# A change to a kernel

A Trainium2 kernel in raw Bass. Each change is traced through the code before it is run; then its result is given, and at the end why.

## The inputs

From the reference program:

~~~python
D_MODEL = 1024
BATCH = 1
SEQ = 256
DEPTH = 4
DEC_BATCH = 8
DEC_SEQ = 1
PAST_LEN = 1024
PAGE_SIZE = 128
N_MIXERS = 3
PLE_DIM = 256
D_FF = 4 * D_MODEL
NORM_EPS = 1e-6
CONV_W = 4
SSD_EXPAND = 2
SSD_D_INNER = SSD_EXPAND * D_MODEL
SSD_HEAD_DIM = 64
SSD_HEADS = SSD_D_INNER // SSD_HEAD_DIM
SSD_GROUPS = 8
SSD_STATE = 128
SSD_CONV_DIM = SSD_D_INNER + 2 * SSD_GROUPS * SSD_STATE
SSD_IN_DIM = SSD_D_INNER + SSD_CONV_DIM + SSD_HEADS
SSD_CHUNK = 128
MOBA_HEADS = 8
MOBA_HEAD_DIM = D_MODEL // MOBA_HEADS
MOBA_BLOCK = 256
MOBA_TOPK = 3
MOBA_QBLOCK = 8
LRU_WIDTH = D_MODEL
LRU_BLOCKS = 8
LRU_BLOCK_W = LRU_WIDTH // LRU_BLOCKS
LRU_C = 8.0
N_SSD_LAYERS = (DEPTH + 2) // 3
N_MOBA_LAYERS = (DEPTH + 1) // 3
N_LRU_LAYERS = DEPTH // 3
N_PAGES = PAST_LEN // PAGE_SIZE
N_POOL_PAGES = (DEC_BATCH * N_PAGES * 5) // 4
kernel_name = 'ssd_moba_rglru_hybrid_step'
~~~

The reference program's inputs, by name, type and shape:

~~~text
x_prompt: float32 [1, 256, 1024]
x_sample: float32 [8, 1, 1024]
state_ssd_conv: float32 [2, 8, 3, 4096]
state_ssd: float32 [2, 8, 32, 64, 128]
cache_k: float32 [1, 80, 128, 8, 128]
cache_v: float32 [1, 80, 128, 8, 128]
page_table: int32 [8, 8]
state_lru_conv: float32 [1, 8, 3, 1024]
state_lru: float32 [1, 8, 1024]
p_prompt: float32 [4, 1, 256, 256]
p_sample: float32 [4, 8, 1, 256]
norm_mix: float32 [4, 1024]
norm_mlp: float32 [4, 1024]
norm_ple: float32 [4, 1024]
norm_final: float32 [1024]
ssd_w_in: float32 [2, 1024, 6176]
ssd_conv_w: float32 [2, 4, 4096]
ssd_conv_b: float32 [2, 4096]
ssd_dt_bias: float32 [2, 32]
ssd_a_log: float32 [2, 32]
ssd_d: float32 [2, 32]
ssd_norm: float32 [2, 2048]
ssd_w_out: float32 [2, 2048, 1024]
moba_w_qkv: float32 [1, 1024, 3072]
moba_w_o: float32 [1, 1024, 1024]
lru_w_in: float32 [1, 1024, 2048]
lru_conv_w: float32 [1, 4, 1024]
lru_conv_b: float32 [1, 1024]
lru_w_a: float32 [1, 8, 128, 128]
lru_b_a: float32 [1, 8, 128]
lru_w_x: float32 [1, 8, 128, 128]
lru_b_x: float32 [1, 8, 128]
lru_lambda: float32 [1, 1024]
lru_w_out: float32 [1, 1024, 1024]
mlp_w_up: float32 [4, 1024, 4096]
mlp_w_down: float32 [4, 4096, 1024]
ple_w_proj: float32 [4, 256, 1024]
ple_w_gate: float32 [4, 1024, 1024]
~~~

## The kernel

This version passes the check below. Parts that the changes do not touch are left out, as marked.

~~~python
from contextlib import ExitStack
import concourse.bass as bass
from concourse import mybir
F32 = mybir.dt.float32
F32R = mybir.dt.float32r
I32 = mybir.dt.int32
ALU = mybir.AluOpType
ACT = mybir.ActivationFunctionType
AX = mybir.AxisListType.X
ds = bass.ds
P = 128
D = 1024
KT = D // P
SEQ = 256
NB = 8
T = SEQ + NB
# ... lines 17 to 19 left out
LAST = CW - 1 + NB
CHUNK = 256
CONVD = 4096
CT = CONVD // P
XT = 16
HEADS = 32
GROUPS = 8
PLE = 256
MH = 8
PAGES = 8
PGX = 4
# ... lines 31 to 34 left out
TILE_B = T * 4
# ... lines 36 to 52 left out
def build_trunk(nc, t_in, t_out):
# ... lines 54 to 56 left out
    with ctx:
        def sb(name, shape, dt=F32):
            return ctx.enter_context(nc.sbuf_tensor(name, shape, dt))
        def sem(name):
            return ctx.enter_context(nc.semaphore(name))
# ... lines 62 to 70 left out
        ident = sb("ident", [P, P])
        ones = sb("ones", [P, P])
        zeros = sb("zeros", [P, 64])
# ... lines 74 to 87 left out
        ptab = sb("ptab", [1, NB * PAGES], I32)
        base = (nc.sbuf_base + 31) // 32 * 32
        arena_bytes = (nc.sbuf_usable_end - base) // 32 * 32
        ctx.enter_context(nc.sbuf_tensor("arena", [P, arena_bytes // 4 - 8], F32))
        def at(name, shape, off, dt=F32):
            n = 4
            for x in shape[1:]:
                n *= x
            assert off % 32 == 0 and off + n <= arena_bytes - 32, (name, off, n, arena_bytes)
            return nc.alloc_sbuf_tensor_at(name, shape, dt, offset=base + off)
        x0 = 2 * XT * TILE_B + XT * TILE_B + 2 * 18944 + 2 * 2144
        x1 = x0 + 3 * KT * TILE_B
        def row(off, items):
            got = {}
            for name, shape, *dt in items:
                n = 4
                for x in shape[1:]:
                    n *= x
                n = (n + 31) // 32 * 32
                if off < x1 and off + n > x0:
                    off = x1
                got[name] = at(name, shape, off, *dt)
                off += n
            return got, off
        xg = at("xg", [P, KT, T], x0)
        xH = at("xH", [P, KT, T], x0 + KT * TILE_B, F32R)
        xL = at("xL", [P, KT, T], x0 + 2 * KT * TILE_B, F32R)
        A0, _ = row(0, [("xrow", [P, 2, D]), ("xrow8", [NB, D]), ("rowA", [104, P]), ("rowB", [96, P]),
                        ("rowC", [P, P]), ("rowD", [P, P]), ("rowE", [64, P])])
        Z, o1 = row(0, [("zs", [P, XT, T]), ("xbc", [P, CT, T])])
        grp, o2 = row(o1, [(f"{n}{b}", s) for b in range(2) for n, s in (
            ("stg", [P, 3, SEQ]), ("sel", [HEADS, 4, P]), ("cbm", [P, 3 * P]), ("xd", [P, 2, 4, 64]),
            ("xde", [P, 2, 4, 64]), ("btm", [P, 2, P]), ("seg", [P, 4, 3 * P]), ("stout", [P, 2, P]))])
        assert o2 + 2 * 2144 == x0
        stt = at("stt", [P, NB, XT * P], x1 - NB * XT * P * 4)
        stx = [stt[:, NB - 1 - n, :].rearrange("p (i c) -> p i c", i=XT) for n in range(NB)]
        bcr, _ = row(2 * XT * TILE_B, [("bcH", [NB, 2 * D], F32R), ("bcL", [NB, 2 * D], F32R)])
        otm, _ = row(XT * TILE_B, [(f"out{b}", [P, XT, P]) for b in range(2)])
        cst, _ = row(o1, [("cst", [NB * 3, CONVD])])
        orow, _ = row(0, [("orow", [LAST, CONVD])])
        cprod, _ = row(o1 + 16384, [("cprod", [P, CT, NB, 3])])
        ysp, o4 = row(o1, [("yH", [P, XT, T], F32R), ("yL", [P, XT, T], F32R)])
        ysq, _ = row(XT * TILE_B, [("ysq", [P, XT, T])])
        gnb, _ = row(2 * XT * TILE_B, [("grs", [GROUPS, T])])
        S, o5 = row(max(o2, o4), [("T0", [P, 2, 268]), ("T1", [P, 2, 268]), ("rawlast", [P, CT, LAST]),
                                     ("spre", [P, CT, NB])])
        cstT, _ = row(o5, [("stT", [P, CT, NB * 3])])
        hv2, _ = row(o5, [("acum", [HEADS, SEQ]), ("vals", [HEADS, 17]), ("hv", [P, XT, 17]),
                          ("tm", [P, 6, HEADS]), ("xdts", [P, XT, NB]), ("ys", [P, XT, NB]),
                          ("ysb0", [P, XT]), ("ysb1", [P, XT]), ("selS0", [NB, P], F32R), ("selS1", [NB, P], F32R), ("bvec", [HEADS, 2])])
        hv3, _ = row(o5 - 4 * CT * NB, [("dx", [P, XT, NB])])
        hv_, _ = row(o1 + 33024, [("wdt", [P, KT, HEADS]), ("R", [HEADS, XT, 17]), ("dt", [HEADS, T]), ("dA", [HEADS, T])])
        dte_, _ = row(o1 + 22784, [("dte", [HEADS, SEQ])])
        xth, _ = row(o1 + 24576, [(f"xth{b}", [P, 4, T]) for b in range(2)])
        spl, _ = row(o1 + 16384, [(f"sp{k}", [HEADS, T]) for k in range(6)])
        M, m1 = row(0, [("qkv", [P, 3 * MH, T]), ("att", [P, KT, T]), ("rowS", [NB, 3, D])])
        pg, m2 = row(m1, [(f"pg{j}", [P, MH, P]) for j in range(PAGES)])
# ... lines 145 to 158 stand in the diff
                        ("hs", [P, KT, T]), ("a2", [P, KT, T]), ("lcst", [NB * 3, D]), ("lst", [NB, D]), ("lstT", [P, KT, NB * 3]),
                        ("lh0", [P, KT, NB]), ("lspre", [P, KT, NB]), ("lrow", [LAST, D]), ("hrow", [9, D]),
                        ("lpr", [P, KT, NB, 3])])
        ml, m0 = row(0, [("aH", [P, 32, T], F32R), ("aL", [P, 32, T], F32R)])
        pin, m0b = row(m0, [("pH", [P, KT, T], F32R), ("pL", [P, KT, T], F32R)])
        mrl, _ = row(m0, [(f"{n}{b}", [P, 2, T]) for b in range(2) for n in ("rl", "ac")])
        mpl, _ = row(m0b, [("wp", [P, 2, D]), ("prow", [P, 2, PLE]), ("prow8", [NB, PLE]),
                     ("pT", [P, 2, T]), ("t1", [P, 2, T])])
        ml.update(mrl)
        ml.update(mpl)
        aH, aL = ml["aH"], ml["aL"]
        ao, _ = row(0, [("oH", [P, KT, T], F32R), ("oL", [P, KT, T], F32R)])
        lo_, _ = row(2 * KT * TILE_B + KT * 268 * 4, [("oH", [P, KT, T], F32R)])
        lo2, _ = row(4 * KT * TILE_B + KT * 268 * 4, [("oL", [P, KT, T], F32R)])
        fin, _ = row(0, [("yfin", [P, KT, T]), ("yrow", [P, 2, D]), ("yrow8", [NB, D])])
        G = [ctx.enter_context(nc.psum_tensor(f"G{p}", [P, 2, 512], F32)) for p in range(2)]
        A = [ctx.enter_context(nc.psum_tensor(f"A{p}", [P, 2, 512], F32)) for p in range(2)]
        bank = [A[0][:, 0, :], A[0][:, 1, :], A[1][:, 0, :], A[1][:, 1, :],
                G[0][:, 0, :], G[0][:, 1, :], G[1][:, 0, :], G[1][:, 1, :]]
        kv_bank, score_bank, pt_bank, out_bank = bank[4:8]
# ... lines 179 to 208 left out
        s_yz, s_ysq, s_gv, s_gs, s_yn, s_yh, s_mixh, s_mixl = (
            sem("s_yz"), sem("s_ysq"), sem("s_gv"), sem("s_gs"), sem("s_yn"), sem("s_yh"), sem("s_mixh"), sem("s_mixl"))
# ... lines 211 to 216 left out
        s_mpT, s_mpt, s_mo, s_moe = sem("s_mpT"), sem("s_mpt"), sem("s_mo"), sem("s_moe")
        s_kst = [sem(f"s_kst{b}") for b in range(2)]
        s_tab = sem("s_tab")
        s_pg = [sem(f"s_pg{j}") for j in range(PAGES)]
        s_px = [sem(f"s_px{k}") for k in range(PGX)]
# ... lines 222 to 225 left out
        s_att, s_pr = sem("s_att"), sem("s_pr")
        s_vd, s_vo, s_vt = sem("s_vd"), sem("s_vo"), sem("s_vt")
# ... lines 228 to 261 left out
        def skewed(eng, n, front, back, mid=lambda g, b: None):
# ... lines 263 to 284 left out
        def _(sp):
            def loads(st, first=0, last=None):
                w = weights(st)
                def body(it):
                    for u in range(unroll_of(st)):
# ... lines 290 to 293 left out
                        if st["kq"] == 1:
                            cols, kq = r * CHUNK, 0
                        else:
                            cols, kq = (it * (unroll_of(st) // st["kq"]) + u // st["kq"]) * CHUNK, u % st["kq"]
# ... lines 298 to 307 left out
            for i in range(DEPTH):
# ... lines 309 to 338 left out
                elif i == 1:
# ... lines 340 to 346 left out
                    for hh in range(MH):
                        b = hh % 2
                        sp.wait_ge(s_msc, hh + 1)
                        sp.dma_start(kp[hh], mh[f"kvt{b}"][:, 0:2]).then_inc(s_kst[b], 16)
                        sp.dma_start(vp[hh], mh[f"kvt{b}"][:, 2:4]).then_inc(s_kst[b], 16)
# ... lines 352 to 365 left out
                if i == 1:
                    for b in range(2):
                        sp.wait_ge(s_kst[b], 32 * MH // 2)
# ... lines 369 to 377 left out
        def _(pe):
            mm = nc.tensor.matmul
            def tr(out, in_, k):
                return nc.tensor.transpose(out, in_, ident[0:k, 0:k])
            def norm_sum(n):
                pe.wait_ge(s_ssq, n + 1)
                mm(bank[0][:, 0:T], ones[:], ssq[:, 0, :], start=True, stop=False)
                mm(bank[0][:, 0:T], ones[:], ssq[:, 1, :], start=False, stop=True).then_inc(s_var, 1)
# ... lines 386 to 429 left out
            tr(bank[2][:, 256:320], A0["rowE"][:], 64).then_inc(s_tp0, 1)
            pe.wait_ge(s_init, 1)
            def ssd(i, q):
                def conv_state(it, u):
                    if is_first(it) and u == 1:
                        pe.wait_ge(s_wdt, 16 * (q + 1))
                        for k in range(KT):
                            t_ = mm(bank[1][0:HEADS, 0:T], hv_["wdt"][:, k, :], xg[:, k, :], start=(k == 0), stop=(k == KT - 1))
                        t_.then_inc(s_dtp, 1)
# ... lines 439 to 441 left out
                    for k in range(CT):
                        t_ = tr(bank[2 + k // 16][:, (k % 16) * 24:(k % 16 + 1) * 24],
                                cst["cst"][:, k * P:(k + 1) * P], 24)
                    t_.then_inc(s_cT, 1)
# ... lines 446 to 455 left out
                def front(g, b):
                    pe.wait_ge(s_stg, g + 1 + GROUPS * q)
                    if not (isinstance(g, int) and g == 0):
                        pe.wait_ge(s_xd, g + GROUPS * q)
                    else:
                        pe.wait_ge(s_dt7, q + 1)
                    stg = grp[f"stg{b}"]
                    for c in range(2):
                        for t in range(2):
                            tr(bank[0][:, (2 * c + t) * P:(2 * c + t + 1) * P], stg[:, t, c * P:(c + 1) * P], P)
                        tr(bank[1][:, c * P:(c + 1) * P], stg[:, 2, c * P:(c + 1) * P], P)
                    xc = Z["xbc"]
                    cg = xc[:, ds(g + 24, 1), 0:SEQ].rearrange("p o t -> p (o t)")
                    mm(bank[2][:, 0:SEQ], stg[:, 2, 0:P], cg, start=True, stop=True)
                    mm(bank[2][:, SEQ:3 * P], stg[:, 2, P:SEQ],
                       xc[:, ds(g + 24, 1), P:SEQ].rearrange("p o t -> p (o t)"), start=True, stop=True).then_inc(s_tp, 1)
                    pe.wait_ge(s_sel, g + 1 + GROUPS * q)
                    if not (isinstance(g, int) and g == 0):
                        pe.wait_ge(s_seg, g + GROUPS * q)
                    for r in range(4):
                        t_ = mm(G[0][:, r // 2, (r % 2) * SEQ:(r % 2 + 1) * SEQ], grp[f"sel{b}"][:, r, :], hv2["acum"][:],
                                start=True, stop=True)
                    t_.then_inc(s_ar, 1)
                def back(g, b):
                    pe.wait_ge(s_M, g + 1 + GROUPS * q)
                    pe.wait_ge(s_M2, g + 1 + GROUPS * q)
                    pe.wait_ge(s_xde, g + 1 + GROUPS * q)
                    if not (isinstance(g, int) and g == 0):
                        pe.wait_ge(s_yev, g + GROUPS * q)
                    w, xd, xde = grp[f"seg{b}"], grp[f"xd{b}"], grp[f"xde{b}"]
                    for r in range(4):
                        o = G[1][64 * (r % 2):64 * (r % 2) + 64, r // 2, 0:SEQ]
                        mm(o, xd[:, 0, r, :], w[:, r, 0:SEQ], start=True, stop=False)
                        mm(G[1][64 * (r % 2):64 * (r % 2) + 64, r // 2, P:SEQ], xd[:, 1, r, :], w[:, r, SEQ:3 * P],
                           start=False, stop=True)
                    for t in range(2):
                        for c in range(2):
                            t_ = mm(G[1][:, t, SEQ:3 * P], xde[:, c, 2 * t:2 * t + 2, :].rearrange("s r p -> s (r p)"),
                                    grp[f"btm{b}"][:, c, :], start=(c == 0), stop=(c == 1), skip_group_check=True)
                    t_.then_inc(s_back, 1)
                skewed(nc.tensor, GROUPS, front, back)
                pe.wait_ge(s_yev, GROUPS * (q + 1))
                for k in range(16):
                    t_ = tr(bank[k // 4][0:NB, (k % 4) * P:(k % 4 + 1) * P], Z["xbc"][:, XT + k, SEQ:T], P)
                t_.then_inc(s_brT, 1)
                pe.wait_ge(s_brE, q + 1)
                with nc.tensor.Fori(0, NB // 2) as it:
                    for b in range(2):
                        pe.wait_ge(s_ssel, it * 2 + (b + 1 + NB * q))
                        pe.wait_ge(s_ot, it * 2 + (b + (NB + 2) * q + 1))
                        for c in range(4):
                            if c == 2:
                                pe.wait_ge(s_bcf, it * 2 + (b + (NB + 2) * q + 1))
                            mm(bank[4 * b + c], hv2[f"selS{b}"][:], bcr["bcH"][:, c * 512:(c + 1) * 512], start=True, stop=False)
                            t_ = mm(bank[4 * b + c], hv2[f"selS{b}"][:], bcr["bcL"][:, c * 512:(c + 1) * 512],
                                    start=False, stop=True)
                            if c == 1:
                                t_.then_inc(s_bb, 1)
                        t_.then_inc(s_bc, 1)
                for g in range(GROUPS):
                    pe.wait_ge(s_yss, GROUPS * q + g + 1)
                    t_ = mm(bank[0][0:GROUPS, 0:T], gsel[:, g, :], ysq["ysq"][:, 2 * g, :], start=(g == 0), stop=(g == GROUPS - 1))
                t_.then_inc(s_gv, 1)
                pe.wait_ge(s_grow, q + 1)
                pe.wait_ge(s_gs, q + 1)
                for g in range(GROUPS):
                    if g >= 4:
                        pe.wait_ge(s_yn, GROUPS * q + g - 3)
                    mm(bank[g % 4][:, 0:T], grow[:, g * P:(g + 1) * P], gnb["grs"][:], start=True, stop=True).then_inc(s_gb, 1)
                def conv_rows(it, u):
# ... lines 526 to 529 left out
                    for k in range(16):
                        t_ = tr(bank[k // 4][0:LAST, (k % 4) * P:(k % 4 + 1) * P], S["rawlast"][:, 16 * (u - 1) + k, :], P)
                        if k % 4 == 3:
                            t_.then_inc(s_orT, 1)
                project(stage[i, "ssd_out"], ysp["yH"], ysp["yL"], after=conv_rows, pairs=mix_count(i) - GROUPS)
            def moba():
                project(stage[1, "qkv"], xH, xL, norm=3)
                qkv, S_ = M["qkv"], slice(SEQ, T)
                pe.wait_ge(s_ev, stage[1, "qkv"]["c0"] + 12)
                for j, dst in enumerate((A[0], A[1], G[0])):
                    for hh in range(MH):
                        t_ = tr(dst[0:NB, hh // 4, (hh % 4) * P:(hh % 4 + 1) * P], qkv[:, 8 * j + hh, S_], P)
                    t_.then_inc(s_rowT, 1)
                for n in range(NB):
                    if n < 2:
                        pe.wait_ge(s_row, n + 1)
                    else:
                        pe.wait_ge(s_kd, PAGES * (n - 1))
                    for c in range(2):
                        t_ = mm(A[n % 2][:, c, :], ident[0:NB, n:n + 1].to_broadcast([NB, P]),
                                M["rowS"][:, 0, c * 512:(c + 1) * 512], start=True, stop=True)
                    t_.then_inc(s_qbc, 1)
                pe.wait_ge(s_kall, 1)
                for j in range(PAGES):
                    tr(A[0][0:64, j // 4, (j % 4) * P:(j % 4 + 1) * P], ms["sS"][:, j, :], P)
                mm(bank[3][0:64, 0:1], ms["qk"][:].rearrange("p b h -> p (b h)"), ones[:, 0:1],
                   start=True, stop=True).then_inc(s_sT, 1)
                pe.wait_ge(s_sP, 1)
                for j in range(PAGES):
                    tr(bank[2][:, j * 64:(j + 1) * 64], ms["sR"][:, j * P:(j + 1) * P], 64)
                mm(bank[3][:, 0:64], ones[0:64, :], ms["dg"][:], start=True, stop=True).then_inc(s_sPT, 1)
                def front(hh):
                    if hh == 0:
                        pe.wait_ge(s_row, 3)
                    else:
                        pe.wait_ge(s_msc, hh)
                    for j in range(4):
# ... lines 567 to 622 stand in the diff
                def states(it, u):
                    if not (is_first(it) and u == 3):
                        return
                    pe.wait_ge(s_lld, 16 * 4)
                    for k in range(KT):
                        tr(bank[2][:, k * 24:(k + 1) * 24], L["lcst"][:, k * P:(k + 1) * P], 24)
                    for k in range(KT):
                        t_ = tr(bank[2][:, 192 + k * 8:200 + k * 8], L["lst"][:, k * P:(k + 1) * P], 8)
                    t_.then_inc(s_lT, 1)
                def gates(n):
# ... lines 633 to 637 left out
                    mm(A[n % 2][:, 0, 0:T], L["wax"][:, n, :], L["xc"][:, n, :], start=True, stop=True)
                    mm(A[n % 2][:, 1, 0:T], L["wax"][:, 8 + n, :], L["xc"][:, n, :], start=True, stop=True).then_inc(s_lg, 1)
# ... lines 640 to 647 left out
                def rows(it, u):
# ... lines 649 to 651 left out
                    for k in range(KT):
                        tr(A[0][0:LAST, k // 4, (k % 4) * P:(k % 4 + 1) * P], L["XR"][:, k, 256:256 + LAST], P)
                    for k in range(KT):
                        t_ = tr(A[1][0:9, k // 4, (k % 4) * P:(k % 4 + 1) * P], L["hs"][:, k, 255:T], P)
                    t_.then_inc(s_loT, 1)
                pe.wait_ge(s_mixl, mix_count(2))
                project(stage[2, "lru_out"], lo_["oH"], lo2["oL"], after=rows)
            def mlp_ple(i):
# ... lines 660 to 662 left out
                for k in range(2):
                    for c in range(2):
                        tr(A[0][:, k, c * P:(c + 1) * P], ml["prow"][:, c, k * P:(k + 1) * P], P)
                    t_ = tr(A[0][:, k, SEQ:T], ml["prow8"][:, k * P:(k + 1) * P], NB)
                t_.then_inc(s_pT, 1)
# ... lines 668 to 672 left out
                def proj(u):
# ... lines 674 to 677 left out
                    for m in range(2):
                        for k in range(2):
                            t_ = mm(A[(u + 1) % 2][:, m, 0:T], ml["wp"][:, k, (2 * u + m) * P:(2 * u + m + 1) * P],
                                    ml["pT"][:, k, :], start=(k == 0), stop=(k == 1))
                    t_.then_inc(s_pj, 1)
# ... lines 683 to 689 left out
            for i in range(DEPTH):
                if i in SSD_LAYERS:
                    ssd(i, i // 3)
                elif i == 1:
# ... lines 694 to 699 left out
            for k in range(KT):
                pe.wait_ge(s_fin, k + 1)
                for c in range(2):
                    tr(G[c][:, k // 4, (k % 4) * P:(k % 4 + 1) * P], fin["yfin"][:, k, c * P:(c + 1) * P], P)
                t_ = tr(A[1][0:NB, k // 4, (k % 4) * P:(k % 4 + 1) * P], fin["yfin"][:, k, SEQ:T], P)
            t_.then_inc(s_finT, 1)
        @block.scalar
        def _(act):
            fn = nc.scalar.activation
            def split(st, it, u):
# ... lines 710 to 716 left out
                fn(whi[u % 2][:], raw[(u + 2) % 4][:], ACT.Copy).then_inc(s_hi, 1)
# ... lines 718 to 731 left out
            def high(n, r):
# ... lines 733 to 735 left out
                fn(split_input(n)[0][:, ds(r * 2, 2), :], xg[:, ds(r * 2, 2), :], ACT.Copy).then_inc(s_xh, 1)
# ... lines 737 to 772 left out
            for u in range(2):
                act.wait_ge(s_raw[u], 16)
                fn(whi[u][:], raw[u][:], ACT.Copy).then_inc(s_hi, 1)
            for r in range(4):
                high(0, r)
            def ssd(i, q):
                xbc, zs, seq = Z["xbc"], Z["zs"], slice(0, SEQ)
                c0 = stage[i, "xbc"]["c0"]
                def tap(r, u):
# ... lines 782 to 787 left out
                    fn(S["rawlast"][:, ds(r * 2, 2), :], S[f"T{u % 2}"][:, :, SEQ:SEQ + LAST], ACT.Copy).then_inc(s_last, 1)
# ... lines 789 to 818 left out
                def stage_in(g, b):
# ... lines 820 to 822 left out
                    fn(grp[f"stg{b}"][:, 0:2, :], xbc[:, ds(g * 2, 2), seq], ACT.Copy)
                    fn(grp[f"stg{b}"][:, 2, :], xbc[:, ds(g + XT, 1), seq].rearrange("p o t -> p (o t)"), ACT.Copy).then_inc(s_stg, 1)
                    fn(grp[f"sel{b}"][:], ident[0:HEADS, ds(g * 4, 4)].unsqueeze(2).to_broadcast([HEADS, 4, P]), ACT.Copy).then_inc(s_sel, 1)
# ... lines 826 to 841 left out
                for a in range(2):
                    fn(bcr["bcH"][:, a * D:(a + 1) * D], A[a][0:NB].rearrange("b a n -> b (a n)"), ACT.Copy).then_inc(s_brH, 1)
                def decayed(n):
                    for t in range(XT):
                        blk = stt[:, ds(n * -1 + (NB - 1), 1), t * P:(t + 1) * P].rearrange("p o n -> p (o n)")
                        f = fn(blk, blk, ACT.Copy, scale=hv2["hv"][:, t, ds(n + 8, 1)])
# ... lines 848 to 860 left out
                with nc.scalar.Fori(0, GROUPS) as g:
                    act.wait_ge(s_yn, g + (GROUPS * q + 1))
                    fn(ysp["yH"][:, ds(g * 2, 2), :], zs[:, ds(g * 2, 2), :], ACT.Copy).then_inc(s_yh, 1)
                def conv_rows(it, u):
                    if is_first(it) and u in (1, 2):
                        for k in range(4):
                            act.wait_ge(s_orT, 8 * q + 4 * (u - 1) + k + 1)
                            half = slice((4 * u + k - 4) * 512, (4 * u + k - 3) * 512)
                            fn(orow["orow"][:, half], bank[k][0:LAST, :], ACT.Copy).then_inc(s_orE, 1)
                splits_out(stage[i, "ssd_out"], 3 * i + 1, after=conv_rows)
            def moba():
                splits(stage[1, "qkv"], norm=3)
                for j, src in enumerate((A[0], A[1], G[0])):
                    act.wait_ge(s_rowT, j + 1)
                    fn(M["rowS"][:, j, :], src[0:NB].rearrange("b a n -> b (a n)"), ACT.Copy).then_inc(s_row, 1)
                with nc.scalar.Fori(0, NB // 2) as it:
                    for b in range(2):
                        for j in range(PAGES):
                            act.wait_ge(s_km, it * 16 + (8 * b + j + 1))
                            for hh in range(4):
                                f = fn(pg[f"pg{j}"][:, hh, :], pg[f"pg{j}"][:, hh, :], ACT.Copy, accum_out=ms[f"sq{b}"][:, j, hh:hh + 1])
                            f.then_inc(s_ka, 1)
                act.wait_ge(s_sR, 1)
                fn(ms["sR"][:, 0:1025], ms["sR"][:, 0:1025], ACT.Exp, scale=SCALE, bias=ms["gsc"][:, 2:3],
                   accum_out=ms["gsc"][:, 3:4]).then_inc(s_sE, 1)
                def weigh(hh):
                    act.wait_ge(s_msc, hh + 1)
                    b = hh % 2
                    sc, nm, rs = mh[f"sc{b}"], mh[f"nm{b}"], mh[f"rs{b}"]
                    fn(sc[:, 0:P], sc[:, 0:P], ACT.Exp, scale=SCALE, bias=nm[:, 0:1], accum_out=rs[:, 0:1])
                    fn(sc[:, P:3 * P], sc[:, P:3 * P], ACT.Exp, scale=SCALE, bias=nm[:, 1:2], accum_out=rs[:, 1:2]).then_inc(s_mex, 1)
                def turned(hh):
                    act.wait_ge(s_mpT, hh + 1)
                    if hh >= 2:
# ... lines 895 to 915 stand in the diff
                XR, xc, thr, la = L["XR"], L["xc"], L["thr"], L["la"]
                def gate_tanh(k):
                    act.wait_ge(s_lg, k + 1)
                    fn(thr[:, k, :], A[k % 2][:, 0, 0:T], ACT.Tanh, scale=0.5, bias=lsp["bah"][:, k:k + 1])
                    fn(L["thi"][:, k, :], A[k % 2][:, 1, 0:T], ACT.Tanh, scale=0.5, bias=lsp["bxh"][:, k:k + 1]).then_inc(s_lth, 1)
                for u in range(4):
                    split(st, 0, u)
                    if u == 0:
                        root(6)
                    if u:
                        act.wait_ge(s_lgl, u)
                        fn(L["a2"][:, 2 * u - 2:2 * u, :], L["a2"][:, 2 * u - 2:2 * u, :], ACT.Tanh, scale=GELU_A).then_inc(s_lgt, 1)
                halves = (slice(0, 4), slice(4, 8))
# ... lines 929 to 950 left out
                for n, s4 in enumerate(halves):
                    act.wait_ge(s_lv, n + 1)
                    fn(thr[:, s4], thr[:, s4], ACT.Sqrt).then_inc(s_lsq, 1)
                for n, s4 in enumerate(halves):
                    act.wait_ge(s_ly, n + 1)
                    fn(lo_["oH"][:, s4], xc[:, s4], ACT.Copy).then_inc(s_mixh, 1)
                split(st, 1, 3)
                def rows(it, u):
# ... lines 959 to 961 left out
                    fn(L["lrow"][:], A[0][0:LAST].rearrange("p a n -> p (a n)"), ACT.Copy).then_inc(s_loE, 1)
                    fn(L["hrow"][:], A[1][0:9].rearrange("p a n -> p (a n)"), ACT.Copy).then_inc(s_loE, 1)
# ... lines 964 to 1000 left out
            for i in range(DEPTH):
                if i in SSD_LAYERS:
                    ssd(i, i // 3)
                elif i == 1:
# ... lines 1005 to 1011 left out
            fn(fin["yrow8"][:], A[1][0:NB].rearrange("p a b -> p (a b)"), ACT.Copy).then_inc(s_finE, 1)
        @block.gpsimd
        def _(pool):
# ... lines 1015 to 1048 left out
            def ssd(i, q):
# ... lines 1050 to 1073 left out
                def group(g, b):
# ... lines 1075 to 1083 left out
                    gp.tensor_tensor(seg, seg, grp[f"cbm{b}"][:].unsqueeze(1).to_broadcast([P, 4 - DH, 3 * P]), ALU.mult).then_inc(s_M2, 1)
# ... lines 1085 to 1089 left out
                def selector(n, b):
                    if not (isinstance(n, int) and n < 2):
                        pool.wait_ge(s_bc, n + (NB * q - 1))
                    gp.tensor_copy(hv2[f"selS{b}"][:], ident[0:NB, ds(n, 1)].to_broadcast([NB, P])).then_inc(s_ssel, 1)
# ... lines 1094 to 1106 left out
                gp.tensor_copy(grow.rearrange("p (g c) -> p g c", g=GROUPS),
                               ident[0:GROUPS, 0:GROUPS].unsqueeze(2).to_broadcast([GROUPS, GROUPS, P])).then_inc(s_grow, 1)
            def moba():
# ... lines 1110 to 1115 left out
                def key_page(n, j):
                    if not (isinstance(n, int) and n == 0):
                        pool.wait_ge(s_kd, n * PAGES + (j - 7))
                        pool.wait_ge(s_ka, n * PAGES + (j - 7))
                    page(t_in["cache_k"], n * PAGES + j, pg[f"pg{j}"], s_pg[j])
                def value_page(turn, s):
                    if isinstance(turn, int) and turn == 0:
                        if s >= PGX:
                            pool.wait_ge(s_kd, PAGES * (NB - 1) + s - PGX + 1)
                            pool.wait_ge(s_ka, PAGES * (NB - 1) + s - PGX + 1)
                    else:
                        pool.wait_ge(s_vd, turn * RING + (s - RING + 1))
# ... lines 1128 to 1182 left out
        def _(dve):
# ... lines 1184 to 1304 left out
            def ssd(i, q):
# ... lines 1306 to 1308 left out
                def sample_conv():
# ... lines 1310 to 1320 left out
                    V.tensor_tensor(S["spre"][:], S["spre"][:], colE[:, q * CT:(q + 1) * CT].unsqueeze(2).to_broadcast([P, CT, NB]), ALU.add).then_inc(s_cE, 1)
# ... lines 1322 to 1363 left out
                V.tensor_tensor_scan(acum[:], ones[0:HEADS, 0:1].to_broadcast([HEADS, SEQ]), dA[:, seq], 0.0, ALU.mult, ALU.add).then_inc(s_dt3, 1)
# ... lines 1365 to 1368 left out
                V.tensor_tensor(hv_["R"][:], vals[:].unsqueeze(1).to_broadcast([HEADS, XT, 17]),
                                pairsel[:].unsqueeze(2).to_broadcast([HEADS, XT, 17]), ALU.mult).then_inc(s_dt5, 1)
# ... lines 1371 to 1392 left out
                def front(g, b):
                    dve.wait_ge(s_tp, g + (GROUPS * q + 1))
                    if not (isinstance(g, int) and g < 2):
                        dve.wait_ge(s_back, g + (GROUPS * q - 1))
                    xd, btm, cbm, seg = (grp[f"{n}{b}"] for n in ("xd", "btm", "cbm", "seg"))
                    for c in range(2):
                        V.tensor_tensor(xd[:, c], bank[0][:, c * SEQ:(c + 1) * SEQ].rearrange("s (r p) -> s r p", p=64),
                                        tm[:, c, ds(g * 4, 4)].unsqueeze(2).to_broadcast([P, 4, 64]), ALU.mult)
                    if not (isinstance(g, int) and g < 2):
                        dve.wait_ge(s_xde, g + (GROUPS * q - 1))
                    V.tensor_copy(btm[:], bank[1][:, 0:SEQ].rearrange("s (c n) -> s c n", c=2))
                    V.tensor_tensor(cbm[:], bank[2][:, 0:3 * P], tri[:], ALU.mult).then_inc(s_xd, 1)
                    dve.wait_ge(s_ar, g + (GROUPS * q + 1))
                    for r in range(4):
                        at_ = G[0][:, r // 2, (r % 2) * SEQ:(r % 2 + 1) * SEQ]
                        V.tensor_scalar(seg[:, r, 0:SEQ], at_, tm[:, 2, ds(g * 4 + r, 1)], 0.0, ALU.subtract, ALU.min)
                        f = V.tensor_scalar(seg[:, r, SEQ:3 * P], at_[:, P:SEQ], tm[:, 3, ds(g * 4 + r, 1)], 0.0, ALU.subtract, ALU.min)
                    f.then_inc(s_seg, 1)
# ... lines 1411 to 1414 left out
                def back(g, b):
                    dve.wait_ge(s_back, g + (GROUPS * q + 1))
                    y = S[f"T{b}"]
                    for t in range(2):
                        V.scalar_tensor_tensor(y[:, t, seq], xbc[:, ds(g * 2 + t, 1), seq].rearrange("p o t -> p (o t)"),
                                               hv[:, ds(g * 2 + t, 1), 16:17].rearrange("p o v -> p (o v)"), G[1][:, t, seq], ALU.mult, ALU.add)
                    dve.drain()
                    if not (isinstance(g, int) and g < 2):
                        dve.wait_ge(s_sto[b], g * 8 + (8 * GROUPS * q - 8 * b))
                    zz = zs[:, ds(g * 2, 2), seq]
                    V.scalar_tensor_tensor(zz, y[:, :, seq], 0.5, zz, ALU.mult, ALU.mult)
                    V.tensor_copy(grp[f"stout{b}"][:], G[1][:, :, SEQ:3 * P]).then_inc(s_yev, 1)
                skewed(V, GROUPS, front, back, mid)
# ... lines 1428 to 1430 left out
                for a in range(2):
                    dve.wait_ge(s_brH, 2 * q + a + 1)
                    f = V.tensor_tensor(bcr["bcL"][:, a * D:(a + 1) * D], A[a][0:NB].rearrange("b a n -> b (a n)"),
# ... lines 1434 to 1437 left out
                V.tensor_tensor(dx[:], xs, hv[:, :, 16:17].to_broadcast([P, XT, NB]), ALU.mult)
                dve.drain().then_inc(s_bcf, 2)
                dve.nop().then_inc(s_ot, 2)
                def outer(n):
                    bb = (A[0], G[0])[n % 2]
                    dve.wait_ge(s_bb, n + NB * q + 1)
                    V.tensor_tensor(otm[f"out{n % 2}"][:].rearrange("p (g e) n -> p g e n", e=2),
                                    bb[:].rearrange("p a (g n) -> p (a g) n", n=P).unsqueeze(2).to_broadcast([P, GROUPS, 2, P]),
                                    xdts[:, :, n].rearrange("p (g e) -> p g e", e=2).unsqueeze(3).to_broadcast([P, GROUPS, 2, P]),
                                    ALU.mult).then_inc(s_ot, 1)
                def contract(n):
                    cc, ysb = (A[1], G[1])[n % 2], hv2[f"ysb{n % 2}"]
                    dve.wait_ge(s_bc, n + NB * q + 1)
                    dve.wait_ge(s_hn, n + NB * q + 1)
                    for t in range(XT):
                        w = slice((t // 2 % 4) * P, (t // 2 % 4) * P + P)
# ... lines 1454 to 1480 left out
                        f = V.scalar_tensor_tensor(zs[:, 2 * g + t, :], zs[:, 2 * g + t, :], colB[:, c:c + 1],
                                                   bank[g % 4][:, 0:T], ALU.mult, ALU.mult)
                    f.then_inc(s_yn, 1)
                    if g:
                        yn_low(g - 1)
                yn_low(GROUPS - 1)
                evacs_out(stage[i, "ssd_out"], add_h, 3 * i + 1)
            def moba():
                qkv, att = M["qkv"], M["att"]
                def qkv_out(r, p):
# ... lines 1491 to 1497 stand in the diff
                        n = it * 2 + b
                        dve.wait_ge(s_qbc, n + 1)
                        for j in range(PAGES):
                            dve.wait_ge(s_pg[j], n * 16 + 16)
                            V.tensor_tensor(pg[f"pg{j}"][:, 0:4, :], pg[f"pg{j}"][:, 0:4, :],
                                            A[b][:, 0, :].rearrange("p (h d) -> p h d", h=4), ALU.mult).then_inc(s_km, 1)
                            for hh in range(4, MH):
                                f = V.tensor_tensor_reduce(pg[f"pg{j}"][:, hh, :], pg[f"pg{j}"][:, hh, :], A[b][:, hh // 4, (hh % 4) * P:(hh % 4 + 1) * P],
                                                           1.0, 0.0, ALU.mult, ALU.add, ms[f"sq{b}"][:, j, hh:hh + 1])
                            f.then_inc(s_kd, 1)
                        dve.drain()
                        dve.wait_ge(s_ka, n * PAGES + PAGES)
                        V.tensor_copy(ms["sS"][:, :, ds(n * 8, 8)], ms[f"sq{b}"][:])
                dve.drain().then_inc(s_kall, 1)
                sR, gs, geq, gsc = ms["sR"], ms["gsum"], ms["geq"], ms["gsc"]
                dve.wait_ge(s_sT, 1)
                V.tensor_copy(sR[:, 0:1024], A[0][0:64].rearrange("p a n -> p (a n)"))
                V.tensor_copy(sR[:, 1024:1025], bank[3][0:64, 0:1])
                dve.drain()
                blocks = sR[:, 0:1024].rearrange("p (n k) -> p n k", n=BLOCKS)
                V.tensor_reduce(gs[:], blocks, AX, ALU.add)
                dve.drain()
                V.tensor_reduce(gsc[:, 0:1], gs[:], AX, ALU.min)
# ... lines 1521 to 1523 left out
                V.tensor_reduce(gsc[:, 1:2], geq[:], AX, ALU.max)
                dve.drain()
                V.tensor_scalar(geq[:], geq[:], gsc[:, 1:2], -BIG, ALU.is_equal, ALU.mult)
                dve.drain()
                V.tensor_tensor(blocks, blocks, geq[:].unsqueeze(2).to_broadcast([64, BLOCKS, 256]), ALU.add)
                dve.drain()
                V.tensor_reduce(gsc[:, 4:5], sR[:, 0:1025], AX, ALU.max)
                dve.drain()
                V.tensor_scalar(gsc[:, 2:3], gsc[:, 4:5], -SCALE, None, ALU.mult).then_inc(s_sR, 1)
                dve.wait_ge(s_sE, 1)
                V.reciprocal(gsc[:, 5:6], gsc[:, 3:4])
                dve.drain()
                V.tensor_scalar(sR[:, 0:1025], sR[:, 0:1025], gsc[:, 5:6], None, ALU.mult)
# ... lines 1537 to 1543 stand in the diff
                V.tensor_tensor(ov, qkv[:, 16:24, S_].rearrange("p h b -> p b h"), ms["bco"][:].rearrange("p (b h) -> p b h", h=MH), ALU.mult)
                def scores(hh):
                    dve.wait_ge(s_mtp, hh + 1)
                    b = hh % 2
                    if hh >= 2:
                        dve.wait_ge(s_mo, hh - 1)
                        dve.wait_ge(s_kst[b], 16 * hh - 16 * b)
                    sc, mx, nm = mh[f"sc{b}"], mh[f"mx{b}"], mh[f"nm{b}"]
                    V.tensor_copy(mh[f"kvt{b}"][:], kv_bank.rearrange("p (j d) -> p j d", j=4))
                    V.tensor_tensor(sc[:], score_bank[:, 0:3 * P], amask[:], ALU.add)
                    dve.drain()
                    V.tensor_reduce(mx[:, 0:1], sc[:, 0:P], AX, ALU.max)
                    V.tensor_reduce(mx[:, 1:2], sc[:, P:3 * P], AX, ALU.max)
                    dve.drain()
                    V.tensor_scalar(nm[:], mx[:], -SCALE, None, ALU.mult).then_inc(s_msc, 1)
                def shares(hh):
                    dve.wait_ge(s_mex, hh + 1)
                    b = hh % 2
                    sc, rs, ri = mh[f"sc{b}"], mh[f"rs{b}"], mh[f"ri{b}"]
                    V.reciprocal(ri[:], rs[:])
                    dve.drain()
                    V.tensor_scalar(sc[:, 0:P], sc[:, 0:P], ri[:, 0:1], None, ALU.mult)
                    V.tensor_scalar(sc[:, P:3 * P], sc[:, P:3 * P], ri[:, 1:2], None, ALU.mult).then_inc(s_mP, 1)
                def head_out(hh):
                    dve.wait_ge(s_mo, hh + 1)
                    V.tensor_copy(att[:, hh, 0:SEQ], out_bank[:, 0:SEQ]).then_inc(s_moe, 1)
                scores(0)
                shares(0)
                for hh in range(MH):
                    if hh + 1 < MH:
                        scores(hh + 1)
                        shares(hh + 1)
                    head_out(hh)
                dve.drain().then_inc(s_att, 1)
                for b in range(2):
# ... lines 1579 to 1587 stand in the diff
                evacs_out(stage[1, "wo"], add_h, 4)
            def lru():
                st = stage[2, "lru_in"]
                XR, xc, la, Gt, ga = L["XR"], L["xc"], L["la"], L["Gt"], L["a2"]
                def gelu_in(u):
                    pair = slice(2 * u, 2 * u + 2)
                    V.tensor_tensor(ga[:, pair], Gt[:, pair], Gt[:, pair], ALU.mult)
                    dve.drain()
                    V.tensor_scalar(ga[:, pair], ga[:, pair], GELU_B, 1.0, ALU.mult, ALU.add)
                    dve.drain()
                    V.tensor_tensor(ga[:, pair], ga[:, pair], Gt[:, pair], ALU.mult).then_inc(s_lgl, 1)
                def gelu_out(u):
                    pair = slice(2 * u, 2 * u + 2)
                    dve.wait_ge(s_lgt, u + 1)
                    V.scalar_tensor_tensor(Gt[:, pair], ga[:, pair], 1.0, Gt[:, pair], ALU.add, ALU.mult)
                def sample_conv():
# ... lines 1604 to 1607 left out
                    for k in range(3):
                        V.tensor_tensor(L["lpr"][:, :, :, k], L["lstT"][:].rearrange("p t (b k) -> p t b k", k=3)[:, :, :, k],
                                        colB[:, k * KT:(k + 1) * KT].unsqueeze(2).to_broadcast([P, KT, NB]), ALU.mult)
                    dve.drain()
                    V.tensor_reduce(L["lspre"][:], L["lpr"][:], AX, ALU.add)
                    dve.drain()
                    V.tensor_tensor(L["lspre"][:], L["lspre"][:], colB[:, 32:40].unsqueeze(2).to_broadcast([P, KT, NB]), ALU.add)
# ... lines 1615 to 1626 left out
                halves = (slice(0, 4), slice(4, 8))
# ... lines 1628 to 1654 left out
                for n, s4 in enumerate(halves):
# ... lines 1656 to 1658 left out
                def low_half(n):
                    dve.wait_ge(s_mixh, 2 + n + 1)
                    V.tensor_tensor(lo2["oL"][:, halves[n]], xc[:, halves[n]], lo_["oH"][:, halves[n]].bitcast(F32), ALU.subtract)
                for n, s4 in enumerate(halves):
# ... lines 1663 to 1688 left out
            def mlp_ple(i):
# ... lines 1690 to 1697 left out
                V.tensor_copy(ml["pT"][:], A[0][:, :, 0:T]).then_inc(s_pTe, 1)
# ... lines 1699 to 1706 left out
                for r in range(4):
# ... lines 1708 to 1714 left out
                    V.scalar_tensor_tensor(t1[:], t1[:], 1.0, A[(r + 1) % 2][:, :, 0:T], ALU.add, ALU.mult).then_inc(s_pje, 1)
# ... lines 1716 to 1759 left out
    for name, shape in OUTPUTS:
# ... lines 1761 to 1764 left out
~~~

## The check

Each version is built for the chip and then run in the instruction-level simulator with its race detector on. The run must end, and the outputs must be finite and agree with the reference within bounds. A version can fail by a data race, a semaphore race, a deadlock, NaN or inf, wrong values, a read of memory that it has not written, or a refusal by the build. The simulator fills memory that was never written with NaN and refuses most reads of bytes that still belong to an earlier tile.

## Change 1, to the kernel above

~~~diff
--- before.py
+++ after.py
@@ -145,14 +145,15 @@
         mh, m3 = row(m2, [(f"{n}{b}", s) for b in range(2) for n, s in (
             ("kvt", [P, 4, P]), ("sc", [P, 3 * P]), ("pt", [P, 3 * P]),
             ("mx", [P, 2]), ("nm", [P, 2]), ("rs", [P, 2]), ("ri", [P, 2]))])
-        ms, m4 = row(m3, [("sS", [P, PAGES, 64]), ("pT8", [P, PAGES, 64]), ("sR", [64, 1056]),
+        ms, m4 = row(m3, [("sS", [P, PAGES, 64]), ("vO0b", [P, PAGES, 64]), ("sR", [64, 1056]),
                           ("qk", [P, NB, MH]), ("gsum", [64, BLOCKS]), ("geq", [64, BLOCKS]),
                           ("gsc", [64, 8]), ("bco", [P, 64]),
                           ("sq0", [P, PAGES, MH]), ("sq1", [P, PAGES, MH])])
-        for name, shape, off in (("dg", [64, 64], 0), ("ov", [P, 64], 256), ("headsel", [P, MH], 512)):
+        for name, shape, off in (("dg", [64, 64], 0), ("ov", [P, 64], 256), ("headsel", [P, 4, MH], 512)):
             ms[name] = at(name, shape, x0 + 4 * MH * P * (PGX + 2) + off)
         pgx = [at(f"pgx{k}", [P, MH, P], x0 + 4 * MH * P * k) for k in range(PGX)]
-        vO = [at(f"vO{b}", [P, MH, P], x0 + 4 * MH * P * (PGX + b)) for b in range(2)]
+        pm = at("pm", [P, PAGES, NB, 4 * MH], x0 + 4 * MH * P * PGX)
+        vO = [at("vO0", [P, MH, P], m3), at("vO1", [P, MH, P], x0)]
         ring = pgx + [pg[f"pg{j}"] for j in range(PAGES)]
         L, l1 = row(0, [("Gt", [P, KT, T]), ("XR", [P, KT, 268]), ("xc", [P, KT, T]), ("thr", [P, KT, T]),
                         ("thi", [P, KT, T]), ("la", [P, KT, T]), ("wax", [P, 16, P]),
@@ -567,56 +568,56 @@
                         tr(kv_bank[:, j * P:(j + 1) * P], qkv[:, 8 + 8 * (j // 2) + hh, (j % 2) * P:(j % 2 + 1) * P], P)
                     mm(score_bank[:, 0:P], qkv[:, hh, 0:P], qkv[:, 8 + hh, 0:P], start=True, stop=True)
                     mm(score_bank[:, P:3 * P], qkv[:, hh, P:SEQ], qkv[:, 8 + hh, 0:SEQ], start=True, stop=True).then_inc(s_mtp, 1)
-                def back(hh):
-                    b = hh % 2
+                def weights_T(hh):
                     pe.wait_ge(s_mP, hh + 1)
                     if hh:
                         pe.wait_ge(s_mpt, hh)
                     for j in range(3):
-                        t_ = tr(pt_bank[:, j * P:(j + 1) * P], mh[f"sc{b}"][:, j * P:(j + 1) * P], P)
+                        t_ = tr(pt_bank[:, j * P:(j + 1) * P], mh[f"sc{hh % 2}"][:, j * P:(j + 1) * P], P)
                     t_.then_inc(s_mpT, 1)
+                def head_sum(hh):
+                    b = hh % 2
                     pe.wait_ge(s_mpt, hh + 1)
                     if hh:
                         pe.wait_ge(s_moe, hh)
                     mm(out_bank[:, 0:SEQ], mh[f"kvt{b}"][:, 2, :], mh[f"pt{b}"][:, 0:SEQ], start=True, stop=False)
                     mm(out_bank[:, P:SEQ], mh[f"kvt{b}"][:, 3, :], mh[f"pt{b}"][:, SEQ:3 * P],
                        start=False, stop=True).then_inc(s_mo, 1)
-                def values(n):
-                    if n >= 2:
-                        pe.wait_ge(s_vo, n - 1)
-                    for j in range(PAGES):
-                        t, c = n * PAGES + j, j % 4
+                def quad(i):
+                    n, half = i // 8, i // 2
+                    if i % 2 == 0:
+                        pe.wait_ge(s_pr, half + 1 if n == 0 else NB + 1)
+                    for c in range(4):
+                        t = 4 * i + c
                         s, turn = t % RING, t // RING
                         if s < PGX:
                             pe.wait_ge(s_px[s], 16 * (turn + 1))
                         else:
                             pe.wait_ge(s_pg[s - PGX], 16 * (NB + turn + 1))
                         for e in range(2):
-                            t_ = mm(A[n % 2][32 * c:32 * c + MH, e, :], ms["pT8"][:, j, n * MH:(n + 1) * MH],
+                            t_ = mm(A[n][32 * c:32 * c + 32, e, :], pm[:, t % PAGES, half, :],
                                     ring[s][:, 4 * e:4 * e + 4, :].rearrange("p h d -> p (h d)"),
-                                    start=(j < 4), stop=(j >= 4), skip_group_check=True)
+                                    start=(i % 8 == 0), stop=(i % 8 == 7), skip_group_check=True)
                         t_.then_inc(s_vd, 1)
                 def gather(n):
                     pe.wait_ge(s_vo, n + 1)
-                    pe.wait_ge(s_moe, min(n + 1, MH))
                     for hh in range(MH):
-                        t_ = mm(out_bank[:, SEQ + n * MH + hh:SEQ + n * MH + hh + 1], vO[n % 2][:, hh, :], ms["headsel"][:, hh:hh + 1],
-                                start=True, stop=True)
+                        t_ = mm(A[0][:, n, 4 * hh:4 * hh + 4], vO[n][:, hh, :], ms["headsel"][:, :, hh], start=True, stop=True)
                     t_.then_inc(s_vt, 1)
-                pe.wait_ge(s_pr, 1)
-                for b in range(2):
-                    for e in range(2):
-                        mm(A[b][:, e, :], zeros[:, 0:1].to_broadcast([P, P]), ms["pT8"][:].rearrange("p j c -> p (j c)"),
-                           start=True, stop=True)
                 front(0)
-                for n in range(NB):
-                    values(n)
-                    if n + 1 < MH:
-                        front(n + 1)
-                    if n:
-                        gather(n - 1)
-                    back(n)
-                gather(NB - 1)
+                for i in range(2 * NB):
+                    h = i // 2
+                    if i % 2:
+                        if h + 1 < MH:
+                            front(h + 1)
+                        weights_T(h)
+                    elif h:
+                        head_sum(h - 1)
+                    if i == 11:
+                        gather(0)
+                    quad(i)
+                head_sum(MH - 1)
+                gather(1)
                 pe.wait_ge(s_mixl, mix_count(1))
                 project(stage[1, "wo"], ao["oH"], ao["oL"])
             def lru():
@@ -895,21 +896,20 @@
                         act.wait_ge(s_mo, hh - 1)
                     fn(mh[f"pt{hh % 2}"][:], pt_bank[:, 0:3 * P], ACT.Copy).then_inc(s_mpt, 1)
                 def summed(n):
-                    act.wait_ge(s_vd, PAGES * (n + 1))
-                    if n >= 2:
-                        act.wait_ge(s_vt, n - 1)
-                    fn(vO[n % 2][:].rearrange("p h d -> p (h d)"), A[n % 2][:].rearrange("p a n -> p (a n)"), ACT.Copy).then_inc(s_vo, 1)
+                    act.wait_ge(s_vd, 4 * PAGES * (n + 1))
+                    fn(vO[n][:].rearrange("p h d -> p (h d)"), A[n][:].rearrange("p a n -> p (a n)"), ACT.Copy).then_inc(s_vo, 1)
                 weigh(0)
-                for n in range(NB):
-                    if n + 1 < MH:
-                        weigh(n + 1)
-                    if n:
-                        summed(n - 1)
-                    turned(n)
-                summed(NB - 1)
-                for part, cols in enumerate((slice(0, SEQ), slice(SEQ, T))):
-                    act.wait_ge(s_att, part + 1)
-                    fn(ao["oH"][:, :, cols], M["att"][:, :, cols], ACT.Copy).then_inc(s_mixh, 1)
+                for hh in range(MH):
+                    if hh == 4:
+                        summed(0)
+                    turned(hh)
+                    if hh + 1 < MH:
+                        weigh(hh + 1)
+                act.wait_ge(s_att, 1)
+                fn(ao["oH"][:, :, 0:SEQ], M["att"][:, :, 0:SEQ], ACT.Copy).then_inc(s_mixh, 1)
+                summed(1)
+                act.wait_ge(s_att, 2)
+                fn(ao["oH"][:, :, SEQ:T], M["att"][:, :, SEQ:T], ACT.Copy).then_inc(s_mixh, 1)
                 splits_out(stage[1, "wo"], 4)
             def lru():
                 st = stage[2, "lru_in"]
@@ -1491,7 +1491,8 @@
                     V.tensor_tensor(qkv[:, ds(r * 2, 2), :], G[p][:, :, 0:T], bc(rstd[:], 2), ALU.mult).then_inc(s_ev, 1)
                 evacs(stage[1, "qkv"], None, qkv_out, norm=3)
                 S_ = slice(SEQ, T)
-                V.tensor_reduce(ms["headsel"][:], ident[:].rearrange("p (c r) -> p r c", c=4)[:, 0:MH, :], AX, ALU.add)
+                V.tensor_reduce(ms["headsel"][:].rearrange("p m h -> p (m h)"), ident[:].rearrange("p (c r) -> p r c", c=4), AX, ALU.add)
+                V.memset(pm[:], 0.0)
                 V.tensor_tensor(ms["qk"][:], qkv[:, 0:8, S_].rearrange("p h b -> p b h"), qkv[:, 8:16, S_].rearrange("p h b -> p b h"), ALU.mult)
                 with V.Fori(0, NB // 2) as it:
                     for b in range(2):
@@ -1537,7 +1538,9 @@
                 dve.drain()
                 V.tensor_scalar(ms["dg"][:], ident[0:64, 0:64], sR[:, 1024:1025], None, ALU.mult).then_inc(s_sP, 1)
                 dve.wait_ge(s_sPT, 1)
-                V.tensor_copy(ms["pT8"][:], bank[2].rearrange("p (j c) -> p j c", j=PAGES))
+                for n in range(NB):
+                    V.tensor_copy(pm[:, :, n, MH * (n % 4):MH * (n % 4) + MH],
+                                  bank[2].rearrange("p (j c) -> p j c", j=PAGES)[:, :, n * MH:(n + 1) * MH]).then_inc(s_pr, 1)
                 V.tensor_copy(ms["bco"][:], bank[3][:, 0:64]).then_inc(s_pr, 1)
                 dve.drain()
                 ov = ms["ov"][:].rearrange("p (b h) -> p b h", h=MH)
@@ -1579,9 +1582,9 @@
                     dve.wait_ge(s_kst[b], 16 * MH)
                 dve.wait_ge(s_mixh, 1)
                 V.tensor_tensor(ao["oL"][:, :, 0:SEQ], att[:, :, 0:SEQ], ao["oH"][:, :, 0:SEQ].bitcast(F32), ALU.subtract)
-                dve.wait_ge(s_vt, NB)
-                V.tensor_tensor(att[:, :, S_].rearrange("p h b -> p b h"), out_bank[:, SEQ:SEQ + 64].rearrange("p (b h) -> p b h", h=MH),
-                                ov, ALU.add)
+                dve.wait_ge(s_vt, 2)
+                V.tensor_tensor(att[:, :, S_].rearrange("p h (n m) -> p n h m", n=2), A[0][:, :, 0:4 * MH].rearrange("p n (h m) -> p n h m", m=4),
+                                ms["ov"][:].rearrange("p (n m h) -> p n h m", n=2, m=4), ALU.add)
                 dve.drain().then_inc(s_att, 1)
                 dve.wait_ge(s_mixh, 2)
                 V.tensor_tensor(ao["oL"][:, :, S_], att[:, :, S_], ao["oH"][:, :, S_].bitcast(F32), ALU.subtract).then_inc(s_mixl, 1)
~~~

### Trace

1. Hunks, in order.
- Layout: `pT8` becomes `vO0b`; `headsel` grows to [P,4,8]; new `pm` [P,8,8,32] at x0+16384; `vO0` moves to arena offset `m3`, `vO1` to `x0`.
- PE: `back` splits into `weights_T` and `head_sum`; `values` becomes `quad(i)`, i=0..15, into `A[n]`; `gather` writes `A[0][:, n]`; the zeroing matmuls and `pe.wait_ge(s_pr, 1)` go; new loop order.
- ACT: `summed` runs twice with a new `s_vd` count and no `s_vt` wait; new order.
- DVE: wider `headsel` reduce; `V.memset(pm)`.
- DVE: eight copies into `pm`, each adding 1 to `s_pr`.
- DVE: final add waits `s_vt`>=2 and reads `A[0]`.

2. Space. `pm` is 8·8·32·4 = 8192 bytes, x0+16384..24576, exactly the old `vO` pair. `dg` starts at 4096·6 = 24576. `headsel` ends at 24576+512+128 = 25216, under x1-x0 = 3·8·1056 = 25344. `vO0` is 4096 bytes from `m3`; `sS` and `vO0b` take 2048 each, provided `row` places them at `m3` rather than at x1. `sR` is spared. `vO1` coincides with `pgx0`. Everything fits.

3. Indexing in `quad`. t = 4i+c, batch half = i//2, page t%8, output group n = i//8. RING is not printed; `ring` has 4+8 = 12 entries. i=0: t=0..3, batch 0, pages 0-3, `start` true. i=1: t=4..7, pages 4-7. i=7: batch 3, `stop`. i=8: A[1], batch 4, `start`. i=15: t=60..63, slots 0..3, turn 5. `pm[:, j, half, :]` is [128,32] with batch weights in columns 8·(half%4)..+8 and zeros elsewhere, so row 32c+8m+h sums batch 4n+m, head h. The memset covers all of `pm` first, with several `dve.drain()` before the copies.

4. Accumulation bits. Does one `start` clear another group's bits? The Trainium skill, "PSUM — Partial Sum Buffer", states that a first matmul clears the bits of its bank only on the 32-partition quadrants it writes. Each (n, e, c) is its own bank and quadrant and gets one `start`. All 32 rows of each quadrant are now written, so the removed zeroing matmuls are not needed for `summed` to read defined data.

5. `gather` arithmetic. `headsel[p, m, h]` is the sum over c of ident[p, 32c+8m+h], the 32 values r=(m h); input view [P,32,4], output [P,32]. The matmul gives out[d,m] = Σp vO[p,hh,d]·headsel[p,m,hh], summed over four quadrants, into columns 4hh+m. The final add maps b = 4n+m on `att`, reads (h m) from `A[0]` and (n m h) from `ov`, whose layout is (b h). All three views are [P,2,8,4]; `ov` and `att` are SBUF, one input is PSUM. The indices agree.

6. `s_pr`. Nine increments now, all from DVE in order. quad(0) waits 1, quad(2) 2, quad(4) 3, quad(6) 4, quad(8) onward 9. Each count covers the copy of batch `half`. The counts are sound for `pm`.

7. Who else touches `A[1]` bank 0 early? The eight copies read `bank[2]`, which is `A[1][:,0]`, and `bco` reads `bank[3]`, `A[1][:,1]`. quad(8) is the first write to `A[1]` and waits `s_pr`>=9, which includes the `bco` copy. `A[0]` was last read by the `sR` copy, before `s_sP`, which PE waits on. Both banks are free when written.

8. `front(0)` now runs without `s_pr`. It writes `kv_bank` (G[0] bank 0) and `score_bank` (G[0] bank 1) after `s_row`>=3, the ACT read of G[0]. The DVE copies touch only A[1]. No overlap arises.

9. Deadlock trace. PE order: front0, quad0, front1, wT0, quad1, hs0, quad2, front2, wT1, quad3, hs1. ACT order: weigh0, turned0, weigh1, turned1. DVE order: scores0, shares0, scores1, shares1, head_out0, scores2. front1 needs `s_msc`>=1 (scores0). wT0 needs shares0, which needs weigh0. turned0 needs wT0. hs0 needs turned0. weigh1 needs scores1, which needs front1. front2 needs scores1. wT1 needs shares1. scores2 needs front2 and `s_mo`>=1. hs1 needs `s_moe`>=1, head_out0, which follows shares1. Middle: ACT `summed(0)` precedes turned(4) and needs `s_vd`>=32, reached at quad(7); wT4 is at i=9; gather(0) at i=11 needs `s_vo`>=1, already given. End: ACT waits `s_att`>=1, which needs head_out7 and hs7, issued after quad15 and before gather(1); then `summed(1)`, gather(1), `s_vt`=2, `s_att`=2. Page refills wait `s_vd`>= t-11, always earlier on PE. No cycle forms.

10. `out_bank` and `pt`. hs(h) waits `s_moe`>=h and `s_mpt`>=h+1; wT(h) waits `s_mpt`>=h; turned waits `s_mo`>=hh-1. These waits are carried over unchanged. `scores(hh)` rewrites `sc{b}` after `s_mo`>=hh-1, which follows wT(hh-2) on PE.

11. `vO0` over `sS`. `sS` is written by DVE before `s_kall` and last read by PE transposes before the `s_sT` matmul. `summed(0)` waits `s_vd`>=32 from later PE matmuls, so the reads are done. `gather(0)` reads under the name `vO0`, written whole by ACT.

12. `vO1` over `pgx0`. The last page into slot 0 is t=60, read in quad15 after `s_px[0]`>=96. `summed(1)` waits `s_vd`>=64. Matmuls complete in program order per the Trainium skill, "TensorE: Matmul & The Clock Gate", so the slot is finished. No further refill exists past t=63. The dropped `s_vt` wait guarded reuse of `vO`, and each `vO` is now written once.

13. `gather` into `A[0]`. gather(0) writes bank 0 after `s_vo`>=1, the end of ACT's read of both `A[0]` banks. gather(1) writes bank 1 after `s_vo`>=2. DVE reads both after `s_vt`>=2. Quads 8-15 use `A[1]`, which ACT reads only after all 64. Each small matmul has `start` and `stop`; clearing bits leaves earlier columns' data intact, and only columns 0..31 are read.

14. The memset of `pm` lies in the `xH` bytes: `xg` spans x0..8448, `xH` 8448..16896, `xL` 16896..25344, so `pm` covers the end of `xH` and most of `xL`. The qkv projection reads them on PE. The memset follows `evacs(stage[1,"qkv"])` on DVE; the body of `evacs` is left out. `qkv_out` reads G after each pair, and the DVE `headsel` write beside it lands in `xL` at the same point, so the last evacuation must already follow the last projection matmul. The next DVE instruction, `qk`, touches other bytes.

15. `oH`, written by ACT at offset 0 over `qkv` after `s_att`>=1, now precedes `summed(1)`. PE's last `qkv` read is front7, before hs7. `summed(1)` and `gather` read no `qkv`. `headsel` reaches PE through later DVE drains and `s_kall`.

16. Weighing. No printed line shows a fault. The riskiest new accesses are ACT's write of `vO1` over ring slot 0, closed by `act.wait_ge(s_vd, 4 * PAGES * (n + 1))`, and quad(8) overwriting `bank[2]` and `bank[3]`, closed by the `NB + 1` wait on `s_pr`. The remaining exposure is the early memset and name aliasing. The forecast is a pass.

Verdict before the run: it passes the check (chance of passing: 72 in 100).

### Result

The version failed with a data race.

~~~text
RaceCondition: Single-core race (core 0)
WRITE(pgx0_157) without proper synchronization with prior op WRITE(vO0_162) which is Activation instruction #686, but this WRITE is only synchronized with Activation instructions through #680. The current op is SDMA packets on SWDGE queue 0 (qPoolDynamic) engines 0,1,2,3,4,5,6,7,8,9,10,11,12,13,14,15 (#106 on engine 0).
Prior Instruction I-11682 : ACT Activation wait:S[s_vd]>=32 out=[dt.float32@vO0_162_set:[[1024, 128], [1, 1024]]] in=[dt.float32@A0_set:[[1024, 128], [1, 1024]], 0, 1, 0] func=ActivationFunctionType.Copy  update:S[s_vo]++1
Current Instruction I-14589 :  PL DMACopy out=[dt.float32@pgx0_157_set:[[1024, 128], [1, 1024]], R64[Pool_bcreg0_lo:Pool_bcreg0_hi]] in=[dt.float32@in_cache_v_set:R[Pool_tmp_14587][[1024, 128], [1, 1024]], R64[Pool_bcreg0_lo:Pool_bcreg0_hi]] queue=qPoolDynamic mode=Copy oob_is_err=True cce_op=AluOpType.bypass single_packet=False ant_dge_precooked=False  update:S[s_px0]+=16
~~~

## Trying a fix

The message sets the SWDGE write of `pgx0_157` against ACT #686, the `summed(0)` write of `vO0_162` after `s_vd`>=32; the DMA is ordered only after ACT #680. The two tiles share bytes. `qkv`, `att` and `rowS` end at 46080, the eight pages at 78848, `mh` at `m3` = 89344, and `x0` = 92864. Only 3520 bytes lie between, so `vO0` at `m3` runs to 93440, 576 bytes into `pgx0`. `row` keeps `sS` at `m3` but moves `vO0b` to `x1`, since 91392 + 2048 passes `x0`. The change's `at("vO0", ..., m3)` assumed both halves adjacent. Ring refills wait on `s_vd`, never on `vO0`. A repair needs 4096 bytes that are dead by `summed(0)`: `x1` holds unused `vO0b`, then `sR`, whose reads end before `quad(0)`. A new tile would lengthen the arena. `vO1` lies wholly in `pgx0`, after its last page.

~~~diff
--- before.py
+++ after.py
@@ -154,5 +154,5 @@
         pgx = [at(f"pgx{k}", [P, MH, P], x0 + 4 * MH * P * k) for k in range(PGX)]
         pm = at("pm", [P, PAGES, NB, 4 * MH], x0 + 4 * MH * P * PGX)
-        vO = [at("vO0", [P, MH, P], m3), at("vO1", [P, MH, P], x0)]
+        vO = [at("vO0", [P, MH, P], x1), at("vO1", [P, MH, P], x0)]
         ring = pgx + [pg[f"pg{j}"] for j in range(PAGES)]
         L, l1 = row(0, [("Gt", [P, KT, T]), ("XR", [P, KT, 268]), ("xc", [P, KT, T]), ("thr", [P, KT, T]),
~~~

`vO0` now covers `x1` to `x1`+4096: 2048 bytes of `vO0b` and the first 2048 of `sR`. `sR` runs to `x1`+6272, so `qk` and `bco` stay clear. PE waits `s_sP` and transposes `sR` before any quad, hence before `s_vd`>=32. The arena does not grow. The main risk is a left-out load, into `prow` over `vO0`, whose wait was chosen for the old layout. A pass is likelier. Chance of passing: 80 in 100.

The patched version passed the check.

The run confirms that moving `vO0` to `x1` removes the race and that the rest of the change passes; the patched version was not run on a chip. The patch cures the fault, adds no wait and gives up no overlap. "would lengthen the arena" is false: `arena_bytes` comes from `nc.sbuf_usable_end`. `vO0b` is unused and could go.

## Why change 1 failed

`row` steps over the range from `x0` to `x1`; `at` checks only alignment and the arena's end. Before the change both `vO` tiles lay past all four `pgx` slots, so the refills needed no order against them.

A chip could be harmed too (not run): the value page or the summed rows can be overwritten, and `gather(0)` reads `vO0` only at `i == 11`.

The trace in hindsight. Step 2 went wrong: "`sS` and `vO0b` take 2048 each, provided `row` places them at `m3` rather than at x1 ... Everything fits." The condition was stated and never tested, though every size it needs is printed.

Step 11 then checked `vO0` against `sS` alone. Step 12 checked ring slot 0 against `vO1`, written after the last refill, but not against `vO0`. The refills for t=36 and 48 wait `s_vd`>=25 and 37, and are unordered with it; the one for t=60 waits `s_vd`>=49, which PE reaches only after `gather(0)`. Step 16 therefore named the wrong riskiest access and missed the printed `at("vO0", [P, MH, P], m3)`. The semaphore counts in steps 6, 9 and 12 hold, and the patched version passed with them unchanged.

To carry over. When a buffer is placed with `at` at a raw offset to overlay entries laid out by `row`, compute both end addresses in bytes and check whether `row` skipped an entry past the reserved range. Then see that the buffer's life, from its write to its last read, is ordered apart from the life of every tensor its bytes really cover, ring slots refilled by DMA included.
